# Down projection: more seven-product steps per column block, precomputed weight sums for some of them, and a new schedule for the activation forms

A Trainium2 kernel in Tile, reviewed for correctness before it was run.

## The reference

~~~python
import jax, jax.numpy as jnp
from jax import lax
import numpy as np
D_MODEL = 2048
BATCH = 1
SEQ = 256
DEPTH = 1
HEAD_DIM = 128
N_FOX = 6
N_SB = 6
N_MEM = 4
N_MEM_TOK = 256
D_FF = 5632
CONV_W = 3
BLOCK_Q = 128
N_BRANCH = 3
EPS = 1e-6
FOX_W = N_FOX * HEAD_DIM
SB_W = N_SB * HEAD_DIM
MEM_W = N_MEM * HEAD_DIM
IN_COLS = 3 * FOX_W + N_FOX + 3 * SB_W + MEM_W + N_BRANCH * D_MODEL
kernel_name = 'fox_stickbreak_memory_gated_hybrid'
def rms_norm(t, g):
    tf = t.astype(jnp.float32)
    y = tf * lax.rsqrt(jnp.mean(tf * tf, axis=-1, keepdims=True) + EPS)
    return (y * g.astype(jnp.float32)).astype(t.dtype)
def split_heads(t, n):
    b, s, _ = t.shape
    return t.reshape(b, s, n, HEAD_DIM).transpose(0, 2, 1, 3)
def merge_heads(t):
    b, h, s, d = t.shape
    return t.transpose(0, 2, 1, 3).reshape(b, s, h * d)
def to_blocks(t):
    b, h, s = t.shape[:3]
    nb = s // BLOCK_Q
    t = t.reshape((b, h, nb, BLOCK_Q) + t.shape[3:])
    return jnp.moveaxis(t, 2, 0)
def from_blocks(t):
    nb, b, h, q, d = t.shape
    return jnp.moveaxis(t, 0, 2).reshape(b, h, nb * q, d)
def forgetting_attention(q, k, v, log_f):
    s_len = q.shape[2]
    scale = HEAD_DIM ** -0.5
    c = jnp.cumsum(log_f, axis=-1)
    key_pos = jnp.arange(s_len)
    def block(args):
        q_blk, c_blk, i = args
        q_pos = i * BLOCK_Q + jnp.arange(BLOCK_Q)
        s = jnp.einsum('bhqd,bhkd->bhqk', q_blk, k).astype(jnp.float32) * scale
        s = s + c_blk[..., :, None] - c[..., None, :]
        s = jnp.where(key_pos[None, :] <= q_pos[:, None], s, -jnp.inf)
        p = jax.nn.softmax(s, axis=-1)
        return jnp.einsum('bhqk,bhkd->bhqd', p.astype(v.dtype), v)
    nb = s_len // BLOCK_Q
    out = lax.map(block, (to_blocks(q), to_blocks(c), jnp.arange(nb)))
    return from_blocks(out)
def stick_breaking_attention(q, k, v):
    s_len = q.shape[2]
    scale = HEAD_DIM ** -0.5
    key_pos = jnp.arange(s_len)
    def block(args):
        q_blk, i = args
        q_pos = i * BLOCK_Q + jnp.arange(BLOCK_Q)
        z = jnp.einsum('bhqd,bhkd->bhqk', q_blk, k).astype(jnp.float32) * scale
        before = key_pos[None, :] < q_pos[:, None]
        log_beta = jax.nn.log_sigmoid(z)
        log_1m = jnp.where(before, log_beta - z, 0.0)
        log_remain = lax.cumsum(log_1m, axis=log_1m.ndim - 1, reverse=True) - log_1m
        a = jnp.where(before, jnp.exp(log_beta + log_remain), 0.0)
        return jnp.einsum('bhqk,bhkd->bhqd', a.astype(v.dtype), v)
    nb = s_len // BLOCK_Q
    out = lax.map(block, (to_blocks(q), jnp.arange(nb)))
    return from_blocks(out)
def memory_attention(q, k, v):
    s = jnp.einsum('bhqd,bhmd->bhqm', q, k).astype(jnp.float32) * (HEAD_DIM ** -0.5)
    p = jax.nn.softmax(s, axis=-1)
    return jnp.einsum('bhqm,bhmd->bhqd', p.astype(v.dtype), v)
def causal_depthwise_conv(u, w, b):
    c = u.shape[-1]
    y = lax.conv_general_dilated(u, w[:, None, :], window_strides=(1,),
                                 padding=[(CONV_W - 1, 0)],
                                 dimension_numbers=('NWC', 'WIO', 'NWC'),
                                 feature_group_count=c)
    return y + b
def setup_inputs(seed: int = 0) -> dict:
    key = jax.random.key(seed)
    ks = jax.random.split(key, 24)
    f32 = jnp.float32
    nrm = lambda k, shape, fan_in: jax.random.normal(k, shape, f32) * (fan_in ** -0.5)
    gain = lambda k, shape: 1.0 + 0.05 * jax.random.normal(k, shape, f32)
    x = jax.random.normal(ks[0], (BATCH, SEQ, D_MODEL), f32)
    mem = jax.random.normal(ks[1], (BATCH, N_MEM_TOK, D_MODEL), f32)
    b_forget = (jnp.linspace(1.0, 6.0, N_FOX, dtype=f32)[None, :]
                + 0.1 * jax.random.normal(ks[4], (DEPTH, N_FOX), f32))
    return {
        'x': x,
        'mem': mem,
        'g_mix': gain(ks[2], (DEPTH, D_MODEL)),
        'w_in': nrm(ks[3], (DEPTH, D_MODEL, IN_COLS), D_MODEL),
        'b_forget': b_forget,
        'g_q_fox': gain(ks[5], (DEPTH, HEAD_DIM)),
        'g_k_fox': gain(ks[6], (DEPTH, HEAD_DIM)),
        'g_mem': gain(ks[7], (DEPTH, D_MODEL)),
        'w_mem_kv': nrm(ks[8], (DEPTH, D_MODEL, 2 * MEM_W), D_MODEL),
        'g_q_mem': gain(ks[9], (DEPTH, HEAD_DIM)),
        'g_k_mem': gain(ks[10], (DEPTH, HEAD_DIM)),
        'w_br_fox': nrm(ks[11], (DEPTH, FOX_W, D_MODEL), FOX_W),
        'w_br_sb': nrm(ks[12], (DEPTH, SB_W, D_MODEL), SB_W),
        'w_br_mem': nrm(ks[13], (DEPTH, MEM_W, D_MODEL), MEM_W),
        'b_gate': 0.01 * jax.random.normal(ks[14], (DEPTH, N_BRANCH, D_MODEL), f32),
        'w_out': nrm(ks[15], (DEPTH, D_MODEL, D_MODEL), D_MODEL),
        'g_ffn': gain(ks[16], (DEPTH, D_MODEL)),
        'w_up': nrm(ks[17], (DEPTH, D_MODEL, 2 * D_FF), D_MODEL),
        'conv_w': nrm(ks[18], (DEPTH, CONV_W, 2 * D_FF), CONV_W),
        'conv_b': 0.01 * jax.random.normal(ks[19], (DEPTH, 2 * D_FF), f32),
        'w_down': nrm(ks[20], (DEPTH, D_FF, D_MODEL), D_FF),
    }
def reference(x, mem, g_mix, w_in, b_forget, g_q_fox, g_k_fox, g_mem, w_mem_kv,
              g_q_mem, g_k_mem, w_br_fox, w_br_sb, w_br_mem, b_gate, w_out,
              g_ffn, w_up, conv_w, conv_b, w_down):
    b, s, _ = x.shape
    cuts = np.cumsum([FOX_W, FOX_W, FOX_W, N_FOX, SB_W, SB_W, SB_W, MEM_W]).tolist()
    for l in range(DEPTH):
        h = rms_norm(x, g_mix[l])
        proj = h @ w_in[l]
        fq, fk, fv, f_logit, sq, sk, sv, mq, gates = jnp.split(proj, cuts, axis=-1)
        qa = rms_norm(split_heads(fq, N_FOX), g_q_fox[l])
        ka = rms_norm(split_heads(fk, N_FOX), g_k_fox[l])
        va = split_heads(fv, N_FOX)
        log_f = jax.nn.log_sigmoid(f_logit.astype(jnp.float32) + b_forget[l].astype(jnp.float32))
        o_fox = merge_heads(forgetting_attention(qa, ka, va, log_f.transpose(0, 2, 1)))
        o_sb = merge_heads(stick_breaking_attention(split_heads(sq, N_SB), split_heads(sk, N_SB),
                                                    split_heads(sv, N_SB)))
        mkv = rms_norm(mem, g_mem[l]) @ w_mem_kv[l]
        mk, mv = jnp.split(mkv, 2, axis=-1)
        qm = rms_norm(split_heads(mq, N_MEM), g_q_mem[l])
        km = rms_norm(split_heads(mk, N_MEM), g_k_mem[l])
        o_mem = merge_heads(memory_attention(qm, km, split_heads(mv, N_MEM)))
        g = jax.nn.sigmoid(gates.reshape(b, s, N_BRANCH, D_MODEL) + b_gate[l])
        merged = (g[:, :, 0] * (o_fox @ w_br_fox[l])
                  + g[:, :, 1] * (o_sb @ w_br_sb[l])
                  + g[:, :, 2] * (o_mem @ w_br_mem[l]))
        x = x + merged @ w_out[l]
        h2 = rms_norm(x, g_ffn[l])
        u = causal_depthwise_conv(h2 @ w_up[l], conv_w[l], conv_b[l])
        u_gate, u_val = jnp.split(u, 2, axis=-1)
        x = x + (jax.nn.silu(u_gate) * u_val) @ w_down[l]
    return x
_drawn_inputs = setup_inputs
def setup_inputs(seed=0):
    import zlib
    import numpy as np
    out = dict(_drawn_inputs(seed))
    spreads = {}
    factors = {'g_q_fox': 6.513,
     'g_k_fox': 7.273,
     'g_mem': 8.0,
     'g_q_mem': 8.0,
     'g_k_mem': 8.0,
     'b_gate': 8.0,
     'conv_b': 29.339,
     'g_ffn': 5.923}
    for name, (base, spread) in spreads.items():
        noise = np.random.default_rng([zlib.crc32(name.encode()), seed]).standard_normal(out[name].shape)
        drawn = base * np.exp(spread * noise) if base else spread * noise
        out[name] = __import__('jax').numpy.asarray(drawn.astype(out[name].dtype))
    for name, factor in factors.items():
        out[name] = (out[name] * factor).astype(out[name].dtype)
    return out
~~~

## The kernel before

This version passed the check below.

Parts that the change does not touch are left out, as marked.

~~~python
from collections import deque
from contextlib import ExitStack
import concourse.bass as bass
import concourse.tile as tile
from concourse import mybir
from concourse.masks import make_identity
from concourse._compat import with_exitstack
F32 = mybir.dt.float32
F32R = mybir.dt.float32r
AF = mybir.ActivationFunctionType
ALU = mybir.AluOpType
AX = mybir.AxisListType
P = 128
S = 256
NT = S // P
D = 2048
KT = D // P
HD = 128
N_FOX, N_SB, N_MEM = 6, 6, 4
FOX_W, SB_W, MEM_W = N_FOX * HD, N_SB * HD, N_MEM * HD
D_FF = 5632
FT = D_FF // P
EPS = 1e-6
SCALE = HD ** -0.5
NEG = -3.0e38
C_LOGIT = 3 * FOX_W
C_SB = C_LOGIT + N_FOX
C_MQ = C_SB + 3 * SB_W
C_GATE = C_MQ + MEM_W
PIECE = 1024
WBUFS = 4
SBUFS = 4
BLOCKS = 14
WINDOW = 2
PLANS = ("eeeee" + "se" * 5 + "sse" + "s" + "eee", "e" + "se" * 3 + "sse" * 4 + "see")
AHEAD = 2
GATE_PLANS = (("e" * 8, "esesesee", "esesesee"), ("eeesesee", "esesesee", "esesesee"))
GATE_SEVENS = 3
OUT_PLANS = ("eeesesee", "eeesesee")
OUT_SEVENS = 2
NSEVEN = tuple(plan.count("s") for plan in PLANS)
@with_exitstack
def hybrid_block(
    ctx: ExitStack,
    tc: tile.TileContext,
    x: bass.AP,
    mem: bass.AP,
    g_mix: bass.AP,
    w_in: bass.AP,
    b_forget: bass.AP,
    g_q_fox: bass.AP,
    g_k_fox: bass.AP,
# ... lines 53 to 67 left out
):
    nc = tc.nc
    nc.scalar.preload_act_table_set("natural_log_exp_and_others")
    cst = ctx.enter_context(tc.tile_pool(name="cst", bufs=1))
    wp = ctx.enter_context(tc.tile_pool(name="wp", bufs=WBUFS))
    xt_pool = ctx.enter_context(tc.tile_pool(name="xt_pool", bufs=1))
    sm = ctx.enter_context(tc.tile_pool(name="sm", bufs=4))
    idle = cst.tile([P, 384], mybir.dt.bfloat16, name="idle")
    nc.vector.memset(idle, 0.0)
    sm_pad = sm.tile([P, 160], F32, tag="pad", bufs=1, name="sm_pad")
    nc.gpsimd.memset(sm_pad, 0.0)
    ppx = ctx.enter_context(ExitStack())
    pp = ppx.enter_context(tc.tile_pool(name="pp", bufs=8, space=bass.MemoryType.PSUM))
    xrs = ctx.enter_context(ExitStack())
    xrp = xrs.enter_context(tc.tile_pool(name="xrp", bufs=1, side="right", reuse_waits="tile"))
    dram = ctx.enter_context(tc.tile_pool(name="dram", bufs=1, space=bass.MemoryType.DRAM))
    pp2 = []
    def bank(name):
        if pp2:
            return two_banks(name)[:, 0]
        return pp.tile([P, 512], F32, tag="bank", name=name)
# ... lines 89 to 94 left out
    waiting, active, window = deque(), [], [WINDOW]
    def later(gen):
        waiting.append(gen)
    def tick():
        while waiting and len(active) < window[0]:
            active.append([waiting.popleft(), 0])
        for a in list(active):
            if a[1] > 0:
# ... lines 103 to 119 left out
    def piece(src, a, n, name):
        raw = wp.tile([P, PIECE], F32, tag="raw", name=f"raw_{name}")
        hi = wp.tile([P, PIECE], F32R, tag="hi", bufs=SBUFS, name=f"hi_{name}")
        lo = wp.tile([P, PIECE], F32R, tag="lo", bufs=SBUFS, name=f"lo_{name}")
        m = a * n
        load = nc.sync.dma_start(raw[:, :m].rearrange("p (a n) -> p a n", a=a), src)
        if pinned[0] or in_order[0]:
            tc.keep_in_program_order(load)
        pin(nc.scalar.copy(hi[:, :m], raw[:, :m]))
        pin(nc.vector.tensor_tensor(lo[:, :m], raw[:, :m], hi[:, :m].bitcast(F32), ALU.subtract))
# ... lines 130 to 133 left out
    def passes(o, xk, t, wh, wl, first, last):
# ... lines 135 to 138 left out
        nc.tensor.matmul(o, lhsT=xh, rhs=wl, start=False, stop=last)
    def product(x_of, w, nk, n0, n, name):
        ps = [bank(f"{name}_{t}") for t in range(NT)]
        wv = w.rearrange("(k p) n -> p k n", p=P)
        for k in range(0, nk, 2):
            a = min(2, nk - k)
            wh, wl = piece(wv[:, k : k + a, n0 : n0 + n], a, n, f"{name}_{k}")
            order = [(j, t) for j in range(a) for t in range(NT)]
            if k + a == nk:
# ... lines 148 to 155 left out
    def transposed(dst, src, g, k, name, between=None):
# ... lines 157 to 172 left out
        if between:
            low(0)
            between()
            high(1)
        else:
            high(1)
            low(0)
        low(1)
    ident = cst.tile([P, P], F32, name="ident")
    make_identity(nc, ident)
    xres = xrp.tile([P, NT, D], F32, name="xres")
    xv = x[0].rearrange("(t p) d -> p t d", p=P)
    mv = mem[0].rearrange("(t p) d -> p t d", p=P)
    memres = xt_pool.tile([P, NT, D], F32, tag="xt", name="memres")
    def load_rows(q, srcs, name):
        n = sum(r for _, r in srcs)
        rows = cst.tile([n, P], F32, name=f"rows_{name}")
# ... lines 190 to 194 left out
    def to_columns(rows, dst, name):
        n = rows.shape[0]
        ps = bank(f"cols_{name}")
        nc.tensor.transpose(ps[:, :n], rows, ident[:n, :n])
        pin(nc.vector.tensor_copy(dst, ps[:, :n]))
    tiles_of = lambda g: g.rearrange("(k p) -> k p", p=P)
    def mem_piece(k):
        pin(nc.sync.dma_start(memres[:, :, k * P : (k + 2) * P], mv[:, :, k * P : (k + 2) * P]))
    rows_mem = load_rows(nc.scalar, [(tiles_of(g_mem[0]), KT)], "mem")
    mem_piece(0)
    bfor = cst.tile([P, N_FOX], F32, name="bfor")
    ones = cst.tile([P, P], F32, name="ones")
    nc.gpsimd.memset(ones, 1.0)
    upto = cst.tile([P, P], F32, name="upto")
    nc.gpsimd.affine_select(
        upto, ones, pattern=[[1, P]], compare_op=ALU.is_ge, fill=0.0, base=0, channel_multiplier=-1
    )
    after = cst.tile([P, P], F32, name="after")
    nc.gpsimd.affine_select(
        after, ones, pattern=[[-1, P]], compare_op=ALU.is_gt, fill=0.0, base=0, channel_multiplier=1
    )
    qscale = cst.tile([P, 1], F32, name="qscale")
    nc.vector.memset(qscale, SCALE)
    keep_busy(7)
    gmem_c = cst.tile([P, KT], F32, name="gmem_c")
    to_columns(rows_mem, gmem_c, "mem")
    gmix_c = cst.tile([P, 2 * KT + 4], F32, name="gmix_c")
# ... lines 222 to 224 left out
    gh = cst.tile([P, 4], F32, name="gh")
    taps = cst.tile([P, 4, 2 * FT], F32, name="taps")
    def constants():
        rows_mix = load_rows(
            nc.gpsimd,
            [(tiles_of(g_mix[0]), KT), (tiles_of(g_ffn[0]), KT)]
            + [(g, 1) for g in (g_q_fox, g_k_fox, g_q_mem, g_k_mem)],
            "mix",
        )
        nc.gpsimd.dma_start(bfor, b_forget[0].partition_broadcast(P))
        taps_rows = block("taps_rows")[: 2 * FT, : 4 * P].rearrange("c (j p) -> c j p", p=P)
        nc.gpsimd.dma_start(taps_rows[:, :3], conv_w[0].rearrange("j (c p) -> c j p", p=P))
        nc.gpsimd.dma_start(taps_rows[:, 3], tiles_of(conv_b[0]))
        yield 3
        to_columns(rows_mix, gmix_c, "mix")
# ... lines 240 to 245 left out
    def rsqrt_mean(dst, ss, n, count, name):
        a = sm.tile([P, 16], F32, tag="nwa", name=f"nwa_{name}")
        t = sm.tile([P, 16], F32, tag="nwt", name=f"nwt_{name}")
        y = sm.tile([P, 16], F32, tag="nwy", name=f"nwy_{name}")
# ... lines 250 to 256 left out
    def square_part(ss, src, n, name):
        for t in range(NT):
            junk = sm.tile([P, 512], F32, tag="junk", bufs=2, name=f"junk_{name}_{t}_{n}")
# ... lines 260 to 264 left out
    def row_rstd(dst, ss, name):
        tot = sm.tile([P, NT], F32, tag="tot", name=f"tot_{name}")
        nc.vector.tensor_reduce(tot, ss, AX.X, ALU.add)
        rsqrt_mean(dst, tot, NT, D, name)
    rstd = cst.tile([P, NT], F32, name="rstd")
    rstd_m = cst.tile([P, NT], F32, name="rstd_m")
    rstd_f = cst.tile([P, NT], F32, name="rstd_f")
    ssm = cst.tile([P, NT, 4], F32, name="ssm")
    ssx = cst.tile([P, NT, 4], F32, name="ssx")
    ssf = cst.tile([P, NT, 4], F32, name="ssf")
    mix = ctx.enter_context(ExitStack())
    op = mix.enter_context(tc.tile_pool(name="op", bufs=1))
    bp = mix.enter_context(tc.tile_pool(name="bp", bufs=BLOCKS))
    gp = mix.enter_context(tc.tile_pool(name="gp", bufs=4))
    def block(name, dt=F32):
        return bp.tile([P, 1024], dt, tag="blk", name=name)
# ... lines 281 to 289 left out
    def norm_heads(ps, rs, name):
        y = plain_heads(ps, rs, name)
        ss = sm.tile([P, NT * 4], F32, tag="hss", name=f"hss_{name}")
        for t in range(NT):
            sq = sm.tile([P, 512], F32, tag="junk", bufs=2, name=f"sq_{name}_{t}")
# ... lines 295 to 298 left out
        r = sm.tile([P, NT * 4], F32, tag="hr", name=f"hr_{name}")
# ... lines 300 to 306 left out
    def heads_T(y, dst, gs, delay, name):
        yield delay
        for pr in range(2):
# ... lines 310 to 317 left out
            if gs[pr] is None:
                nc.vector.tensor_copy(out_v, ps)
            else:
                nc.vector.tensor_scalar(out_v, ps, gs[pr], None, ALU.mult)
            if pr == 0:
                yield
        issued.add(name)
    memT = op.tile([P, KT, 2 * S], F32R, tag="ot", name="memT")
    def x_piece(k):
        pin(nc.sync.dma_start(xres[:, :, k * P : (k + 2) * P], xv[:, :, k * P : (k + 2) * P]))
    def x_squares():
        for j in range(4):
# ... lines 330 to 351 left out
    for k in range(KT):
# ... lines 353 to 363 left out
        elif 6 <= k < 14:
            x_piece(2 * (k - 6))
        kv_part(k, 0, *kvp.pop((k, 0)))
        if k == 3:
            later(constants())
        if 5 <= k < 9:
            square_part(ssm, memres, k - 5, "m")
        if k < 7:
            transposed(memT, memres, gmem, 2 * k + 2, "mT")
        if k == 9:
            row_rstd(rstd_m, ssm, "m")
            xT = xt_pool.tile([P, KT, 2 * S], F32R, tag="xt", name="xT")
        if k >= 9:
            transposed(xT, xres, gmix, 2 * (k - 9), "xT")
        kv_part(k, 1, *kvp.pop((k, 1)))
        tick()
    pinned[0] = False
# ... lines 381 to 385 left out
    for t in range(NT):
        nc.scalar.activation(vm[:, t], kv[1][t], AF.Copy, scale=rstd_m[:, t : t + 1])
    later(x_squares())
    later(heads_T(y, kmT, (gh[:, 3:4], gh[:, 3:4]), 2, "mk"))
    proj = lambda n0, n, name: product(lambda k: xT[:, k], w_in[0], KT, n0, n, name)
    oT = op.tile([P, N_FOX + N_SB + N_MEM, 2 * S], F32R, tag="ot", name="oT")
    def softmax_rows(dst, src, name):
        nm = sm.tile([P, 1], F32, tag="nm", name=f"nm_{name}")
        nc.vector.tensor_reduce(nm, src, AX.X, ALU.max, negate=True)
        rs = sm.tile([P, 1], F32, tag="rs", name=f"rs_{name}")
# ... lines 396 to 409 left out
    gxp = gx.enter_context(tc.tile_pool(name="gx", bufs=1, side="right", reuse_waits="tile"))
    rbc = cst.tile([P, S], F32, name="rbc")
    nrstd = cst.tile([P, NT], F32, name="nrstd")
    FS3, FS1, FS2, FS4 = range(4)
    xf = [gxp.tile([P, 4, 2, P], F32R, name=f"xf{p}") for p in range(GATE_SEVENS)]
    def x_forms(p):
        flat = xT[:, 2 * p : 2 * p + 3].rearrange("p k s -> p (k s)").bitcast(F32)
        v = flat[:, :1024].rearrange("p (k l t q) -> p k l t q", k=2, l=2, t=NT)
        d = sm.tile([P, 512], F32, tag="junk", bufs=2, name=f"xd_{p}").rearrange("p (f l q) -> p f l q", f=2, l=2)
# ... lines 419 to 477 left out
    fl = cst.tile([P, NT, N_FOX], F32, name="fl")
# ... lines 479 to 483 left out
    lf = cst.tile([P, NT, N_FOX], F32, name="lf")
    ab = cst.tile([P, NT, N_FOX], F32, name="ab")
    cq = cst.tile([P, NT, N_FOX], F32, name="cq")
# ... lines 487 to 499 left out
    def fox_head(h):
# ... lines 501 to 509 left out
        A = bank(f"fa_{h}")
        B = bank(f"fb_{h}")
# ... lines 512 to 550 left out
    def sb_head(h):
# ... lines 552 to 555 left out
        Z = bank(f"z_{h}")
# ... lines 557 to 576 left out
    for h in range(N_SB):
        later(sb_head(h))
    ps = proj(C_SB + 1536, 512, "s3")
    vs[0] = rows_of(block("vs0"))
# ... lines 581 to 605 left out
    def load_1k(src, name):
        at = ring[0][turns[0] % len(ring[0])]
        turns[0] += 1
        if at == "w":
            raw = wp.tile([P, PIECE], F32, tag="raw", name=name)
        elif at == "g":
            raw = gxp.tile([P, PIECE], F32, tag="more", name=name)
        else:
            raw = block(name)
        keep(nc.sync.dma_start(raw, src))
        return raw
    def halves(src, name):
        n = src.shape[1]
        hi = wp.tile([P, PIECE], F32R, tag="hi", bufs=SBUFS, name=f"hi_{name}")
        lo = wp.tile([P, PIECE], F32R, tag="lo", bufs=SBUFS, name=f"lo_{name}")
# ... lines 621 to 631 left out
    def by_eight(p, src, X, name, first, last, A):
# ... lines 633 to 637 left out
        def use(k):
            def run():
                if first and k == 2 * p:
                    X.extend(bank(f"{name}_x{i}") for i in range(4))
                for t in range(NT):
                    for n in range(2):
                        triple(X[2 * t + n], A(k, t), w[k][n], first and k == 2 * p)
            return run
        def close():
            for t in range(NT):
                for n in range(2):
                    for k in (2 * p, 2 * p + 1):
                        triple(X[2 * t + n], A(k, t), w[k][n], last=k == 2 * p + 1)
        k0, k1 = 2 * p, 2 * p + 1
        return [(make(k0), (lambda: None) if last else use(k0)), (make(k1), close if last else use(k1))]
    def by_seven(p, src, X, Y, name, first, last, A, F):
        k0, k1 = 2 * p, 2 * p + 1
        w, raw = {}, {}
        add = lambda o, i: keep(nc.vector.tensor_tensor(o, o, i, ALU.add))
        def p0():
            raw[0] = load_1k(src(k0), f"raw_{name}_{k0}")
            (w["00"],) = halves(raw[0][:, :512], f"{name}_{k0}")
        def p1():
            raw[1] = load_1k(src(k1), f"raw_{name}_{k1}")
# ... lines 662 to 670 left out
        def u0():
            if first:
                Y.extend(bank(f"{name}_y{i}") for i in range(4))
            triple(Y[0], A(k0, 0), w["00"], first, last)
        def u1():
            triple(X[0], A(k1, 0), w["10"])
# ... lines 677 to 686 left out
    def behind(n, do):
        todo_at.setdefault(n, []).append(do)
    def gate_block(nn, b, plan, alone):
        name = f"g{nn}_{b}"
        src = lambda k: wv_in[:, k, C_GATE + b * D + nn * PIECE : C_GATE + b * D + (nn + 1) * PIECE]
        X, Y, bgs, gs = [], [], [], []
        s, ns = 0, plan.count("s")
        straight = list(range(KT // 2 - 1, ns - 1, -1))
        rs = lambda t: rstd[:, t : t + 1]
        nr = lambda t: nrstd[:, t : t + 1]
        stt = lambda o, i, r, c, op: pin(nc.vector.scalar_tensor_tensor(o, i, r, c, ALU.mult, op))
        tt = lambda o, i, c: pin(nc.vector.tensor_tensor(o, i, c, ALU.add))
        def bias():
            for n in range(2):
                n0 = nn * PIECE + n * 512
                bg = gp.tile([P, 512], F32, tag="bg", name=f"bg_{name}_{n}")
                keep(nc.sync.dma_start(bg, b_gate[0, b, n0 : n0 + 512].partition_broadcast(P)))
                bgs.append(bg)
        def gather():
            gs.extend(rows_of(block(f"{name}_{n}")) for n in range(2))
            e, f = (sm.tile([P, 512], F32, tag="junk", bufs=2, name=f"{c}_{name}") for c in "ef")
# ... lines 708 to 718 left out
        def evict():
            if not ns:
                gs.extend(rows_of(block(f"{name}_{n}")) for n in range(2))
            for t in range(NT):
                for n in range(2):
                    stt(gs[n][:, t], X[2 * t + n], rs(t), gs[n][:, t] if ns else bgs[n], ALU.add)
            gates[nn, b] = gs
        def curve(n):
            g = gates[nn, b][n]
            pin(nc.scalar.activation(g, g, AF.Sigmoid))
        for i, c in enumerate(plan):
            if c == "s":
                g_steps.extend(by_seven(s, src, X, Y, name, s == 0, s == ns - 1, x_of, xf_of))
                s += 1
                if s == ns:
                    behind(len(g_steps) - 1, lambda: later(gather()))
            else:
                g_steps.extend(by_eight(straight.pop(0), src, X, name, i == 0, i == len(plan) - 1, x_of))
            if i == 0:
                behind(len(g_steps) - 1, bias)
        assert not straight
        end = len(g_steps) - 1
        behind(end, finish)
        behind(end if alone else end + 1, evict)
        for n in range(2):
            behind(end if alone else end + (5 if ns else 13) + n, lambda n=n: curve(n))
    def run_gates():
        for prep, _ in g_steps[:AHEAD]:
            prep()
        for i, (_, use) in enumerate(g_steps):
            if i + AHEAD < len(g_steps):
                g_steps[i + AHEAD][0]()
            use()
            for f in todo_at.pop(i, []):
                f()
            tick()
# ... lines 755 to 760 left out
    def merged_fixed(acc, n):
        yield 2
        tps = []
        for pr in range(2):
            mT[2 * n + pr] = block(f"mT_{n}_{pr}", F32R).rearrange("p (j s) -> p j s", j=2)
            tps.append(bank(f"mt_{n}_{pr}"))
            for j in range(2):
                for t in range(NT):
# ... lines 769 to 798 left out
    for nn in range(2):
        for b in range(3):
            gate_block(nn, b, GATE_PLANS[nn][b], b == 2)
            if nn == 0 and b == 0:
                behind(len(g_steps) - 1, first_pin)
                behind(len(g_steps) - 1, more_raws)
        run_gates()
        pinned[0] = False
        if nn == 1:
            gx.close()
            xrs2 = ctx.enter_context(ExitStack())
            xrp2 = xrs2.enter_context(tc.tile_pool(name="xrp2", bufs=1, side="right", reuse_waits="tile"))
            xres = xrp2.tile([P, NT, D], F32, name="xagain")
            again = [slice(n * 512, (n + 1) * 512) for n in range(4)]
        for n in range(2 * nn, 2 * nn + 2):
            n0 = n * 512
            gate = [gates[nn, b][n % 2] for b in range(3)]
            acc = rows_of(block(f"acc_{n}"))
            for i, (w, k0, nk, b) in enumerate(branches):
                if nn == 1 and again:
                    c = again.pop(0)
                    nc.gpsimd.dma_start(xres[:, :, c], xv[:, :, c])
                if n == 2 and 0 < i <= OUT_SEVENS:
                    m_forms(i - 1)
                ps = product(lambda k: oT[:, k0 + k], w[0], nk, n0, 512, f"b{n}_{b}")
                for t in range(NT):
                    g = gate[b]
                    if i == 0:
                        nc.vector.tensor_tensor(acc[:, t], g[:, t], ps[t], ALU.mult)
                    else:
                        nc.vector.tensor_tensor(g[:, t], g[:, t], ps[t], ALU.mult)
                        nc.vector.tensor_tensor(acc[:, t], acc[:, t], g[:, t], ALU.add)
            later(merged_T(acc, n) if n % 2 == 0 else merged_fixed(acc, n))
    hT = xt_pool.tile([P, KT, 2 * S], F32R, tag="xt", name="hT")
    rb = sm.tile([P, 512], F32, tag="junk", bufs=2, name="rb")[:, :S].rearrange("p (t s) -> p t s", t=NT)
# ... lines 834 to 849 left out
    xkeep = [dram.tile([P, NT, 512], F32, name=f"xkeep{n}") for n in range(4)]
# ... lines 851 to 856 left out
    def out_block(nn, plan):
        name = f"o{nn}"
        src = lambda k: wv_out[:, k, nn * PIECE : (nn + 1) * PIECE]
        X, Y = [], []
        s, ns = 0, plan.count("s")
        straight = list(range(ns, KT // 2))
        xr = lambda t, n: xres[:, t, nn * PIECE + n * 512 : nn * PIECE + (n + 1) * 512]
        tt = lambda o, a, b, op=ALU.add: keep(nc.vector.tensor_tensor(o, a, b, op))
        e, f = [], []
        def part(j):
            if j == 0:
                e.append(sm.tile([P, 512], F32, tag="junk", bufs=2, name=f"e_{name}"))
                f.append(sm.tile([P, 512], F32, tag="junk", bufs=2, name=f"f_{name}"))
# ... lines 870 to 872 left out
            elif j == 1:
                tt(f[0], e[0], Y[2])
                tt(e[0], e[0], Y[3])
                tt(xr(0, 1), xr(0, 1), f[0], ALU.subtract)
            else:
                tt(xr(1, 0), xr(1, 0), e[0])
                tt(e[0], e[0], Y[2])
                tt(xr(1, 1), xr(1, 1), e[0], ALU.subtract)
        def results():
# ... lines 882 to 884 left out
            for n in range(2 * nn, 2 * nn + 2):
                nc.gpsimd.dma_start(xkeep[n], xres[:, :, n * 512 : (n + 1) * 512])
                later(hidden_T(n))
        for i, c in enumerate(plan):
            if c == "s":
                g_steps.extend(by_seven(s, src, X, Y, name, s == 0, s == ns - 1, m_of, mf_of))
                s += 1
                if s == ns:
                    for j in range(3):
                        behind(len(g_steps) - 1 + j, lambda j=j: part(j))
            else:
                g_steps.extend(by_eight(straight.pop(0), src, X, name, i == 0, i == len(plan) - 1, m_of))
        assert not straight
        behind(len(g_steps) - 1 if nn else len(g_steps), results)
    ring[0], turns[0] = "wbwbwbw", 0
    for nn in range(2):
# ... lines 901 to 907 left out
    pp2.append(pp2x.enter_context(tc.tile_pool(name="pp2", bufs=4, space=bass.MemoryType.PSUM, reuse_waits="tile")))
    def two_banks(name):
        return pp2[0].tile([P, 2, 512], F32, tag="pair", name=name)
    ff = ctx.enter_context(tc.tile_pool(name="ff", bufs=1, reuse_waits="tile"))
    aT = ff.tile([P, FT, 2 * S], F32R, name="aT")
    side = ctx.enter_context(ExitStack())
    uv = ctx.enter_context(ExitStack())
    upv = w_up[0].rearrange("(k p) n -> p k n", p=P)
    dv = w_down[0].rearrange("(k p) n -> p k n", p=P)
    cps, ys = [], {}
    def conv_pool():
        assert not waiting and not active
        xrs2.close()
        sp = side.enter_context(tc.tile_pool(name="sp", bufs=2, reuse_waits="tile"))
        cp = uv.enter_context(tc.tile_pool(name="cp", bufs=4, side="right", reuse_waits="tile"))
        us = [cp.tile([P, 2, S + 2], F32, bufs=1, name=f"u{i}") for i in range(2)]
# ... lines 924 to 926 left out
    def scratch(name):
        return sm.tile([P, 512], F32, tag="junk", bufs=2, name=name).rearrange("p (i s) -> p i s", i=2)
    def conv(ps, f, s):
        cp, us, _ = cps
        u = us[f // 2 % 2]
        taps_of = lambda j, i: taps[:, j, s * FT + f + i : s * FT + f + i + 1]
        tail = f >= FT - 4 and s == 1
        cr = scratch(f"cr_{f}_{s}")
        nc.scalar.copy(cr, ps[:, :, S:])
# ... lines 936 to 939 left out
        y = cp.tile([P, 2, S], F32, tag="y", name=f"y_{f}_{s}")
# ... lines 941 to 949 left out
        if s == 0:
            nc.scalar.activation(y, y, AF.Silu)
            ys[f] = y
        else:
            g = ys.pop(f)
            nc.vector.tensor_tensor(g, g, y, ALU.mult)
            if tail:
                yield
            a = aT[:, f : f + 2]
            nc.scalar.copy(a[:, :, :S], g)
            if tail:
                yield
            nc.vector.tensor_tensor(a[:, :, S:], g, a[:, :, :S].bitcast(F32), ALU.subtract)
            ended.append(f)
    ended = []
    made = {}
    asked = [(0, p) for p in range(NSEVEN[0])] + [(1, p) for p in range(NSEVEN[1])]
    def weight_sums(nb, p):
        n0 = nb * PIECE
        r = [
            cps[2].tile([P, 2, 512], F32, tag=f"r{j}", bufs=1 + j, name=f"r{j}_{nb}_{p}") for j in range(2)
        ]
        for j, n in ((0, 1), (0, 0), (1, 1), (1, 0)):
            tc.keep_in_program_order(
                nc.sync.dma_start(r[j][:, n], dv[:, 2 * p + j, n0 + n * 512 : n0 + (n + 1) * 512])
            )
            yield 1
        yield 1
        add = lambda o, i: tc.keep_in_program_order(nc.vector.tensor_tensor(o, o, i, ALU.add))
        add(r[0][:, 0], r[0][:, 1])
        yield 1
        add(r[1][:, 1], r[0][:, 0])
        add(r[1][:, 0], r[1][:, 1])
        T = dram.tile([P, PIECE], F32, name=f"T_{nb}_{p}")
        made[nb, p] = T
        yield 2
        nc.gpsimd.dma_start(T, r[1].rearrange("p b n -> p (b n)"))
    adding = []
    def add_on():
        for a in list(adding):
            if a[1] > 1:
                a[1] -= 1
                continue
            try:
                a[1] = next(a[0])
            except StopIteration:
                adding.remove(a)
    for f0 in range(0, FT, 4):
        for s in range(2):
            pairs = [two_banks(f"u{f0 + i}_{s}") for i in (0, 2)]
            c0 = s * D_FF + f0 * P
            if asked and f0 // 2 + s > 0:
                adding.append([weight_sums(*asked.pop(0)), 0])
            for k in range(0, KT, 2):
                hi, lo = piece(upv[:, k : k + 2, c0 : c0 + 512], 2, 512, f"u{f0}_{s}_{k}")
                for j in range(2):
                    first, last = k + j == 0, k + j == KT - 1
                    for i, part in ((0, hi), (1, hi), (0, lo), (1, lo), (2, hi), (3, hi), (2, lo), (3, lo)):
                        ps = pairs[i // 2][:, i % 2]
                        c = slice(i * P, (i + 1) * P)
                        if part is hi:
                            nc.tensor.matmul(ps, lhsT=hi[:, j, c], rhs=hT[:, k + j, :], start=first, stop=False)
                        else:
                            nc.tensor.matmul(ps[:, :S], lhsT=lo[:, j, c], rhs=hT[:, k + j, :S], start=False, stop=last)
                add_on()
                tick()
            if not cps:
                conv_pool()
            for i in (0, 2):
                later(conv(pairs[i // 2], f0 + i, s))
    assert not asked
    while adding:
        add_on()
    dn = []
    def down_pool():
        if not dn:
            assert len(cps) == 3 and len(ended) == FT // 2
            uv.close()
            side.close()
            dn.append(ctx.enter_context(tc.tile_pool(name="dn", bufs=4, side="right", reuse_waits="tile")))
# ... lines 1030 to 1033 left out
    sf = xt_pool.tile([P, 10, 3, 2, P], F32R, tag="xt", name="sf")
# ... lines 1035 to 1044 left out
    def forms(p):
        flat = aT[:, 2 * p : 2 * p + 3].rearrange("p k s -> p (k s)").bitcast(F32)
        v = flat[:, :1024].rearrange("p (k l t q) -> p k l t q", k=2, l=2, t=NT)
        d = sm.tile([P, 512], F32, tag="junk", bufs=2, name=f"fd_{p}").rearrange("p (f l q) -> p f l q", f=2, l=2)
        r = down_pool().tile([P, 512], F32, tag="fr", bufs=1, name=f"fr_{p}").rearrange("p (f q) -> p f q", f=4)
# ... lines 1050 to 1058 left out
        yield
        to = sf[:, p] if p < 10 else form_of(p, slice(0, 3))
        last = form_of(p, FS4)
        keep(nc.scalar.copy(to[:, :, 0], r[:, :3]))
        keep(nc.scalar.copy(last[:, 0], r[:, FS4]))
        yield
        keep(tt(to[:, :, 1], r[:, :3], to[:, :, 0].bitcast(F32), ALU.subtract))
        keep(tt(last[:, 1], r[:, FS4], last[:, 0].bitcast(F32), ALU.subtract))
    turn = [0]
    def buffer(name):
        turn[0] += 1
        if turn[0] > 10 and turn[0] % 3 == 0:
            return down_pool().tile([P, PIECE], F32, tag="more", bufs=2, name=name)
        return wp.tile([P, PIECE], F32, tag="raw", name=name)
    def load(src, name):
        raw = buffer(f"raw_{name}")
        keep(nc.sync.dma_start(raw, src))
        return raw
    def parts(src, name):
        n = src.shape[1]
        hi = wp.tile([P, PIECE], F32R, tag="hi", bufs=SBUFS, name=f"hi_{name}")
        lo = wp.tile([P, PIECE], F32R, tag="lo", bufs=SBUFS, name=f"lo_{name}")
        keep(nc.scalar.copy(hi[:, :n], src))
        keep(nc.vector.tensor_tensor(lo[:, :n], src, hi[:, :n].bitcast(F32), ALU.subtract))
        return [(hi[:, i : i + 512], lo[:, i : i + 512]) for i in range(0, n, 512)]
    def three(o, ah, al, w, first=False, last=False):
        nc.tensor.matmul(o, lhsT=ah, rhs=w[0], start=first, stop=False)
        nc.tensor.matmul(o, lhsT=al, rhs=w[0], start=False, stop=False)
        nc.tensor.matmul(o, lhsT=ah, rhs=w[1], start=False, stop=last)
    def a_of(k, t):
        a = aT[:, k]
        return a[:, t * P : (t + 1) * P], a[:, S + t * P : S + (t + 1) * P]
    def f_of(p, f):
        to = form_of(p, f)
        return to[:, 0], to[:, 1]
    steps = []
    def eight(p, n0, X, first, last):
        w = {}
        def make(k):
            def prep():
                w[k] = parts(load(dv[:, k, n0 : n0 + PIECE], f"d{n0}_{k}"), f"d{n0}_{k}")
            return prep
        def use(k):
            def run():
                for t in range(NT):
                    for n in range(2):
                        three(X()[t][n], *a_of(k, t), w[k][n], first and k == 2 * p)
            return run
        def close():
            for t in range(NT):
                for n in range(2):
                    for k in (2 * p, 2 * p + 1):
                        three(X()[t][n], *a_of(k, t), w[k][n], last=k == 2 * p + 1)
        k0, k1 = 2 * p, 2 * p + 1
        steps.append((make(k0), (lambda: None) if last else use(k0)))
        steps.append((make(k1), close if last else use(k1)))
    def seven(p, n0, X, Y, first, last):
        k0, k1 = 2 * p, 2 * p + 1
        name = f"{n0}_{p}"
        w, raw = {}, {}
        def p0():
            raw[0] = load(dv[:, k0, n0 : n0 + PIECE], f"s{n0}_{k0}")
            (w["00"],) = parts(raw[0][:, :512], f"s{n0}_{k0}")
        def p1():
            raw[1] = load(dv[:, k1, n0 : n0 + PIECE], f"s{n0}_{k1}")
            w["10"], w["11"] = parts(raw[1], f"s{n0}_{k1}")
        def p2():
            raw[2] = load(made[n0 // PIECE, p], f"t{name}")
            raw[3] = down_pool().tile([P, PIECE], F32, tag="t13", bufs=2, name=f"t13_{name}")
            keep(nc.vector.tensor_tensor(raw[3][:, :512], raw[0][:, :512], raw[0][:, 512:], ALU.add))
            keep(nc.vector.tensor_tensor(raw[3][:, 512:], raw[0][:, 512:], raw[1][:, 512:], ALU.add))
            w["T4"], w["T2"] = parts(raw[2], f"t42_{name}")
        def p3():
            w["T1"], w["T3"] = parts(raw[3], f"t13_{name}")
        def u0():
            three(Y()[0], *a_of(k0, 0), w["00"], first, last)
        def u1():
            three(X()[0][0], *a_of(k1, 0), w["10"])
            three(X()[0][1], *f_of(p, FS4), w["11"])
        def u2():
            three(Y()[1], *f_of(p, FS2), w["T2"], first, last)
            three(X()[1][0], *a_of(k1, 1), w["T4"])
        def u3():
            three(Y()[2], *f_of(p, FS1), w["T1"], first, last)
            three(Y()[3], *f_of(p, FS3), w["T3"], first, last)
        steps.extend(((p0, u0), (p1, u1), (p2, u2), (p3, u3)))
    xrows = {}
    def residual(nb):
        for t in range(NT):
            for n in range(2):
                xrows[nb, t, n] = down_pool().tile([P, 512], F32, tag="xr", name=f"xr_{nb}_{t}_{n}")
                nc.gpsimd.dma_start(xrows[nb, t, n], xkeep[2 * nb + n][:, t])
    def gather(nb, Y):
        yield 2
        xr = lambda t, n: xrows[nb, t, n]
        e, f = (sm.tile([P, 512], F32, tag="junk", bufs=2, name=f"{c}_{nb}") for c in "ef")
# ... lines 1155 to 1167 left out
    def start(nb):
# ... lines 1169 to 1171 left out
        else:
            pp2x.close()
            pp3 = ctx.enter_context(tc.tile_pool(name="pp3", bufs=8, space=bass.MemoryType.PSUM, reuse_waits="tile"))
            b = [pp3.tile([P, 512], F32, tag="bank", name=f"d{nb}_{i}") for i in range(8)]
# ... lines 1176 to 1178 left out
    def results(nb):
        for t in range(NT):
            for n in range(2):
                parts_ = 2 if (nb, t, n) == (1, 1, 1) else 1
                for i in range(parts_):
                    w = 512 // parts_
                    oc = slice(i * w, (i + 1) * w)
                    xc = slice(nb * PIECE + n * 512 + i * w, nb * PIECE + n * 512 + (i + 1) * w)
                    xr = xrows[nb, t, n][:, oc]
                    keep(nc.vector.tensor_tensor(xr, xr, banks[nb][0][t][n][:, oc], ALU.add))
                    (nc.scalar if nb else nc.gpsimd).dma_start(ov[:, t, xc], xr)
    formed = 0
    after_step = {}
    def at(n, do):
        after_step.setdefault(n, []).append(do)
    for nb, plan in enumerate(PLANS):
        n0 = nb * PIECE
        ns, s = plan.count("s"), 0
        X, Y = (lambda nb=nb: banks[nb][0]), (lambda nb=nb: banks[nb][1])
        straight = list(range(FT // 2 - 1, ns - 1, -1)) if nb else list(range(ns, FT // 2))
        n_done = 0
        if nb == 0:
            at(-1, lambda: start(0))
        for i, c in enumerate(plan):
            if c == "s":
                seven(s, n0, X, Y, s == 0, s == ns - 1)
                s += 1
                if s == ns:
                    at(len(steps) - 1, lambda nb=nb: later(gather(nb, banks[nb][1])))
            else:
                eight(straight.pop(0), n0, X, i == 0, i == len(plan) - 1)
                n_done += 1
                if n_done == 4:
                    at(len(steps) - 1, lambda nb=nb: residual(nb))
                if formed < ns and n_done >= 4 - 2 * nb:
                    at(len(steps) - 2, lambda p=formed: later(forms(p)))
                    formed += 1
        assert s == ns and not straight and formed >= ns
        at(len(steps) - 1, finish)
        at(len(steps) - 1, lambda nb=nb: results(nb))
        if nb == 0:
            at(len(steps) - 1, lambda: start(1))
    window[0] = 4
    for f in after_step.pop(-1):
        f()
    for prep, _ in steps[:AHEAD]:
        prep()
    for i, (_, use) in enumerate(steps):
        if i + AHEAD < len(steps):
            steps[i + AHEAD][0]()
        use()
        todo = after_step.pop(i, [])
        for f in todo:
            f()
        tick()
    finish()
_INS = [
# ... lines 1236 to 1238 left out
_OUTS = [((1, 256, 2048), 'float32')]
def kernel(**inputs):
# ... lines 1241 to 1247 left out
    for name in _INS:
        a = _np.ascontiguousarray(inputs[name])
        arrays[f"in_{name}_dram"] = a
        args.append(nc.dram_tensor(f"in_{name}_dram", a.shape, _mybir.dt.from_np(a.dtype), kind="ExternalInput").ap())
    for i, (shape, dtype) in enumerate(_OUTS):
        dt = _mybir.dt.from_np(_np.dtype(dtype))
        args.append(nc.dram_tensor(f"out_{i}_dram", shape, dt, kind="ExternalOutput").ap())
    with _tile.TileContext(nc) as tc:
        hybrid_block(tc, *args)
    r = _run(nc, [arrays], core_ids=[0])
    got = tuple(r.results[0][f"out_{i}_dram"] for i in range(len(_OUTS)))
    return got[0]
~~~

## The change

The change moves more row pairs of the down projection from eight products to seven, raising the counts from 8 and 12 to 9 and 14. For the pairs in `ALL_FOUR`, all four weight sums are formed during the up projection and parked in DRAM. The down phase then loads T1 and T3 rather than adding them on VectorE, and it skips half of the first weight row. Weight-sum jobs start every seventh tick so that 23 of them fit, and a `FORMS` table says how many activation forms to queue after each straight step, so that denser runs of seven-product steps find theirs ready.

~~~diff
--- before.py
+++ after.py
@@ -31,10 +31,12 @@
 WBUFS = 4
 SBUFS = 4
 BLOCKS = 14
 WINDOW = 2
-PLANS = ("eeeee" + "se" * 5 + "sse" + "s" + "eee", "e" + "se" * 3 + "sse" * 4 + "see")
+PLANS = ("eeeee" + "se" * 2 + "sse" * 3 + "s" + "eee", "e" + "sse" * 4 + "ssse" + "sssee")
+ALL_FOUR = {(0, 0), (0, 1), (0, 2), (0, 3)} | {(1, p) for p in range(5, 14)}
 AHEAD = 2
+FORMS = ((0, 0, 0, 1, 2, 2, 1), (0, 1))
 GATE_PLANS = (("e" * 8, "esesesee", "esesesee"), ("eeesesee", "esesesee", "esesesee"))
 GATE_SEVENS = 3
 OUT_PLANS = ("eeesesee", "eeesesee")
 OUT_SEVENS = 2
@@ -968,24 +970,28 @@
         n0 = nb * PIECE
         r = [
             cps[2].tile([P, 2, 512], F32, tag=f"r{j}", bufs=1 + j, name=f"r{j}_{nb}_{p}") for j in range(2)
         ]
-        for j, n in ((0, 1), (0, 0), (1, 1), (1, 0)):
+        for j, n in ((1, 1), (1, 0), (0, 1), (0, 0)):
             tc.keep_in_program_order(
                 nc.sync.dma_start(r[j][:, n], dv[:, 2 * p + j, n0 + n * 512 : n0 + (n + 1) * 512])
             )
             yield 1
         yield 1
         add = lambda o, i: tc.keep_in_program_order(nc.vector.tensor_tensor(o, o, i, ALU.add))
+        four = (nb, p) in ALL_FOUR
         add(r[0][:, 0], r[0][:, 1])
+        if four:
+            add(r[0][:, 1], r[1][:, 1])
         yield 1
         add(r[1][:, 1], r[0][:, 0])
         add(r[1][:, 0], r[1][:, 1])
-        T = dram.tile([P, PIECE], F32, name=f"T_{nb}_{p}")
-        made[nb, p] = T
-        yield 2
-        nc.gpsimd.dma_start(T, r[1].rearrange("p b n -> p (b n)"))
-    adding = []
+        made[nb, p] = [dram.tile([P, PIECE], F32, name=f"T{j}_{nb}_{p}") for j in range(1 + four)]
+        if four:
+            nc.gpsimd.dma_start(made[nb, p][1], r[0].rearrange("p b n -> p (b n)"))
+        yield 1
+        nc.gpsimd.dma_start(made[nb, p][0], r[1].rearrange("p b n -> p (b n)"))
+    adding, n_ticks = [], [0]
     def add_on():
         for a in list(adding):
             if a[1] > 1:
                 a[1] -= 1
@@ -997,10 +1003,8 @@
     for f0 in range(0, FT, 4):
         for s in range(2):
             pairs = [two_banks(f"u{f0 + i}_{s}") for i in (0, 2)]
             c0 = s * D_FF + f0 * P
-            if asked and f0 // 2 + s > 0:
-                adding.append([weight_sums(*asked.pop(0)), 0])
             for k in range(0, KT, 2):
                 hi, lo = piece(upv[:, k : k + 2, c0 : c0 + 512], 2, 512, f"u{f0}_{s}_{k}")
                 for j in range(2):
                     first, last = k + j == 0, k + j == KT - 1
@@ -1010,8 +1014,11 @@
                         if part is hi:
                             nc.tensor.matmul(ps, lhsT=hi[:, j, c], rhs=hT[:, k + j, :], start=first, stop=False)
                         else:
                             nc.tensor.matmul(ps[:, :S], lhsT=lo[:, j, c], rhs=hT[:, k + j, :S], start=False, stop=last)
+                n_ticks[0] += 1
+                if asked and n_ticks[0] > 8 and n_ticks[0] % 7 == 2:
+                    adding.append([weight_sums(*asked.pop(0)), 0])
                 add_on()
                 tick()
             if not cps:
                 conv_pool()
@@ -1071,9 +1078,9 @@
             return down_pool().tile([P, PIECE], F32, tag="more", bufs=2, name=name)
         return wp.tile([P, PIECE], F32, tag="raw", name=name)
     def load(src, name):
         raw = buffer(f"raw_{name}")
-        keep(nc.sync.dma_start(raw, src))
+        keep(nc.sync.dma_start(raw[:, : src.shape[1]], src))
         return raw
     def parts(src, name):
         n = src.shape[1]
         hi = wp.tile([P, PIECE], F32R, tag="hi", bufs=SBUFS, name=f"hi_{name}")
@@ -1115,19 +1122,24 @@
     def seven(p, n0, X, Y, first, last):
         k0, k1 = 2 * p, 2 * p + 1
         name = f"{n0}_{p}"
         w, raw = {}, {}
+        four = (n0 // PIECE, p) in ALL_FOUR
         def p0():
-            raw[0] = load(dv[:, k0, n0 : n0 + PIECE], f"s{n0}_{k0}")
+            n = 512 if four else PIECE
+            raw[0] = load(dv[:, k0, n0 : n0 + n], f"s{n0}_{k0}")
             (w["00"],) = parts(raw[0][:, :512], f"s{n0}_{k0}")
         def p1():
             raw[1] = load(dv[:, k1, n0 : n0 + PIECE], f"s{n0}_{k1}")
             w["10"], w["11"] = parts(raw[1], f"s{n0}_{k1}")
         def p2():
-            raw[2] = load(made[n0 // PIECE, p], f"t{name}")
+            raw[2] = load(made[n0 // PIECE, p][0], f"t{name}")
             raw[3] = down_pool().tile([P, PIECE], F32, tag="t13", bufs=2, name=f"t13_{name}")
-            keep(nc.vector.tensor_tensor(raw[3][:, :512], raw[0][:, :512], raw[0][:, 512:], ALU.add))
-            keep(nc.vector.tensor_tensor(raw[3][:, 512:], raw[0][:, 512:], raw[1][:, 512:], ALU.add))
+            if four:
+                keep(nc.sync.dma_start(raw[3], made[n0 // PIECE, p][1]))
+            else:
+                keep(nc.vector.tensor_tensor(raw[3][:, :512], raw[0][:, :512], raw[0][:, 512:], ALU.add))
+                keep(nc.vector.tensor_tensor(raw[3][:, 512:], raw[0][:, 512:], raw[1][:, 512:], ALU.add))
             w["T4"], w["T2"] = parts(raw[2], f"t42_{name}")
         def p3():
             w["T1"], w["T3"] = parts(raw[3], f"t13_{name}")
         def u0():
@@ -1209,11 +1221,12 @@
                 eight(straight.pop(0), n0, X, i == 0, i == len(plan) - 1)
                 n_done += 1
                 if n_done == 4:
                     at(len(steps) - 1, lambda nb=nb: residual(nb))
-                if formed < ns and n_done >= 4 - 2 * nb:
-                    at(len(steps) - 2, lambda p=formed: later(forms(p)))
-                    formed += 1
+                for _ in range(FORMS[nb][min(n_done, len(FORMS[nb])) - 1]):
+                    if formed < ns:
+                        at(len(steps) - 2, lambda p=formed: later(forms(p)))
+                        formed += 1
         assert s == ns and not straight and formed >= ns
         at(len(steps) - 1, finish)
         at(len(steps) - 1, lambda nb=nb: results(nb))
         if nb == 0:
~~~

## The check

The check is the build for the chip, then a run in the instruction-level simulator with its race detector on. The run must end, and the outputs must be finite and agree with the reference within bounds. The ways it can end:

A. it passes
B. a data race: two accesses to the same memory (SBUF, PSUM or DRAM) that nothing orders, a PSUM bank conflict among them
C. a semaphore race: a wait that different increments can meet, or an increment or clear that is not ordered with a wait and can change what the wait sees
D. deadlock or hang: instructions wait on each other for ever, whether the build finds the cycle, the simulator stops, or the run times out
E. NaN or inf turns up in an output or on the way
F. wrong values: finite, but they differ from the reference by more than the check allows
G. a read of memory that was never written or still holds another tile's data, or an access out of bounds
H. the build refuses the kernel: no space, an operand or instruction that the hardware rules do not allow, or a check of the builder such as low-precision accumulation
I. the chip stops the program with an error

## The review, before the run

**Plan counts.** Block 0 has 9 `s` and 13 `e`; block 1 has 14 and 8. Both total 22 = `FT // 2`. `FORMS` brings `formed` to 9 by the tenth `e` of block 0 and to 14 by the sixth `e` of block 1, so the asserts hold. The tightest form in block 0 is p=8. It is queued at the first step of the `e` before its `s`, the same distance the old plan gave p=7.

**Weight-sum jobs.** There are 11·2·8 = 176 ticks, and starts fall at 9, 16, …, 163 for the 23 jobs, so `assert not asked` holds. `conv_pool()` runs after tick 8, so `cps[2]` exists. A job started at tick t loads r1 at t and t+1, loads r0 at t+2 and t+3, adds at t+5 and t+6, and stores r1 at t+7. The next job first writes r0 at t+9, after every access to the old r0 has been written. One r0 slot and two r1 slots suffice.

**Sums.** `add(r[0][:, 1], r[1][:, 1])` comes after T1 has consumed B01 and before `r[1][:, 1]` becomes T2. So r0 = [T1, T3] and r1 = [T4, T2], which matches the `parts` unpacking. In `p0`, a `four` pair never reads columns 512 and up of `raw[0]`. Tile tracks the DRAM tiles from writer to reader.

**Load buffers.** At most three raw tiles are live across p0 to p2, against four `raw` slots plus `more`. `t13` is filled in p2 and consumed in p3, with two slots. `hi` and `lo` lifetimes are unchanged. PSUM start and stop flags still follow `first` and `last`.

**Forms storage.** p now reaches 13, and `form_of` is not shown. The descending `straight` order in block 1 suggests that p≥10 reuses spent parts of `aT`, which would extend to 13. This is a smaller doubt.

**The forms schedule: least trust.** `r` in `forms` is allocated with `tag="fr", bufs=1`. The generator has three stages:
- A writes `r`.
- B copies `r` on ScalarE under `keep`.
- C subtracts from `r` under `keep`.

Previously one form was queued per `e`. Consecutive `e` steps are two ticks apart, so the old form's C was emitted in the same tick as, and just before, the next form's A. One slot was exactly enough.

`FORMS[0]` now queues two forms after the same step at `n_done` 5 and 6. With `window[0] = 4`, `tick()` admits both and advances them together. Steps 0–9 are the first five `e`, so forms 1 and 2 are queued at step 8:
- tick 8: A1, A2
- tick 9: B1, B2 (ScalarE, kept)
- step 10: prep of step 12 (`p2` of the first `s`) emits kept `hi` on ScalarE, then kept `lo` on VectorE
- tick 10: C1, C2 (kept)

A2's first write needs the single `fr` slot, which is free only after C1. If A is kept on the same engine as C, then C1 stands behind A2 and the cycle is immediate.

If A is not kept, a longer cycle remains with `tt` on VectorE. C1 is kept behind `lo`, `lo` needs `hi`, `hi` is kept behind B2, and B2 needs A2. Tile may move other ready work around a blocked write, but the kept instructions remove that freedom. The second pair, at `n_done` 6, repeats the pattern.

An escape would need `keep` to be only a preference, or `tt` to run on another engine with A unpinned. The visible code suggests neither.

**Numerics.** T1 and T3 are the same fp32 sums as before. Five more seven-product pairs (3 in total for the new counts: 1 in block 0, 2 in block 1) add little error.

Chances: A 20%, B 1%, C 1%, D 69%, E 1%, F 2%, G 2%, H 4%, I 0%.

Forecast: D

## The result

The version deadlocked.

~~~text
DeadlockException: Deadlock detected!
Tile xr_1_0_0_13060 (needed by I-13061, InstDMACopy from kernel.py::1162) is waiting for a slot of tag 'xr' of pool 'dn' (bufs=4); all of that tag's slots are held by xr_0_0_0_11744, xr_0_0_1_11746, xr_0_1_0_11748, xr_0_1_1_11750.
Tile fr_2_11782 (needed by I-11785, InstTensorTensor from kernel.py::1063) is waiting for a slot of tag 'fr' of pool 'dn' (bufs=1); all of that tag's slots are held by fr_1_11775.
Tile raw_t0_1_11913 (needed by I-11914, InstDMACopy from kernel.py::1082) is waiting for a slot of tag 'more' of pool 'dn' (bufs=2); all of that tag's slots are held by raw_d0_29_11847, raw_s0_1_11788.
If the tiles on a line above must be live at the same time, raise bufs= for their tag or give some of them another tag.
  line 1268, in kernel: with _tile.TileContext(nc) as tc:
~~~

## The repair

A later version passed the same check. Against the failing version:

~~~diff
--- before.py
+++ after.py
@@ -29,19 +29,18 @@
 C_GATE = C_MQ + MEM_W
 PIECE = 1024
 WBUFS = 4
 SBUFS = 4
 BLOCKS = 14
 WINDOW = 2
 PLANS = ("eeeee" + "se" * 2 + "sse" * 3 + "s" + "eee", "e" + "sse" * 4 + "ssse" + "sssee")
 ALL_FOUR = {(0, 0), (0, 1), (0, 2), (0, 3)} | {(1, p) for p in range(5, 14)}
 AHEAD = 2
-FORMS = ((0, 0, 0, 1, 2, 2, 1), (0, 1))
 GATE_PLANS = (("e" * 8, "esesesee", "esesesee"), ("eeesesee", "esesesee", "esesesee"))
 GATE_SEVENS = 3
 OUT_PLANS = ("eeesesee", "eeesesee")
 OUT_SEVENS = 2
 NSEVEN = tuple(plan.count("s") for plan in PLANS)
 @with_exitstack
 def hybrid_block(
     ctx: ExitStack,
     tc: tile.TileContext,
@@ -1216,22 +1215,25 @@
                 seven(s, n0, X, Y, s == 0, s == ns - 1)
                 s += 1
                 if s == ns:
                     at(len(steps) - 1, lambda nb=nb: later(gather(nb, banks[nb][1])))
             else:
                 eight(straight.pop(0), n0, X, i == 0, i == len(plan) - 1)
                 n_done += 1
                 if n_done == 4:
                     at(len(steps) - 1, lambda nb=nb: residual(nb))
-                for _ in range(FORMS[nb][min(n_done, len(FORMS[nb])) - 1]):
-                    if formed < ns:
-                        at(len(steps) - 2, lambda p=formed: later(forms(p)))
-                        formed += 1
+                if nb == 0 and n_done == 4:
+                    for p in range(ns):
+                        at(len(steps) - 2 + 5 * p, lambda p=p: later(forms(p)))
+                    formed = ns
+                elif nb == 1 and formed < ns and n_done >= 2:
+                    at(len(steps) - 2, lambda p=formed: later(forms(p)))
+                    formed += 1
         assert s == ns and not straight and formed >= ns
         at(len(steps) - 1, finish)
         at(len(steps) - 1, lambda nb=nb: results(nb))
         if nb == 0:
             at(len(steps) - 1, lambda: start(1))
     window[0] = 4
     for f in after_step.pop(-1):
         f()
     for prep, _ in steps[:AHEAD]:
~~~

## Which parts matter

Each of these was run through the same check:

- only the part of the repair at lines 1225 to 1228 (from `for _ in range(FORMS[nb][min(n_done, len(FORMS[nb])) - 1]):`) of the failing version: passed the check

## Why

**The lines.** The fault is in the new queueing loop:

`for _ in range(FORMS[nb][min(n_done, len(FORMS[nb])) - 1]):`

`FORMS[0]` is `(0, 0, 0, 1, 2, 2, 1)`, so the fifth and sixth straight steps of block 0 each queue two forms at one step. Each form takes `r` with `tag="fr", bufs=1`.

**The order in code.** Block 0 opens with five `e`, which are steps 0 to 9. Form 0 is queued at step 6, and forms 1 and 2 are both queued at step 8. `window[0] = 4` lets `tick()` admit both. By the visible `yield`s a form opens by writing `r`, then copies it on ScalarE one tick later, and makes its last reads (`ALU.subtract`) one tick after that.

- Tick 8: form 0's last reads, form 1's first write of `fr`, form 2's first write of `fr`.
- Trip 9 prep: `p1` of the first `s`, which loads and splits `raw_s0_1`.
- Tick 9: the ScalarE copies of forms 1 and 2.
- Tick 10: the last reads of form 1, then of form 2.

The holder's tile `fr_1` is first written before the waiter's, but its last reads stand after the waiter's first write. Form 2 waits for form 1's slot. That slot is freed only by instructions written later, under `keep`. The tile numbers agree with this count: `fr_1_11775`, `fr_2_11782`, then `raw_s0_1_11788`.

**The link that closes the cycle.** The waiting I-11785 is an InstTensorTensor at line 1063, inside the left-out part of `forms`. Whether it is kept, and on which engine, cannot be read. The message favours its being kept on the engine of the later subtracts. `raw_s0_1` is still held, and pair (0, 0) is in `ALL_FOUR`, so its only readers are the copy and subtract of trip 9's prep. Those come after form 2's write and before any later stage of forms 1 and 2. The load of `raw_d0_29` comes later still and did get a slot, so the blockage did not stop the sync queue.

**The other two lines are consequences.**
- `raw_t0_1` is the 18th call of `buffer`, so it takes a `more` slot. Its holders are calls 12 and 15, and their reads precede it in code but are stuck.
- `xr_1_0_0` belongs to `residual(1)`. Its holders are released by `results(0)`, which is also earlier in code.

**Why the earlier version passed.** It queued one form per `e`, and `e` steps are at least two ticks apart. The older form's last reads then came, at the closest, just before the next form's first write in the same tick, and otherwise in an earlier tick.

**The repair.** It queues block 0's forms with `at(len(steps) - 2 + 5 * p, lambda p=p: later(forms(p)))`, at steps 6, 11, …, 46. Each form has finished two ticks after it starts, so no second `fr` tile is asked for early. Each is also complete before its `s` needs it: form 8 ends at tick 48, and its first use is step 53. The run of this part alone passed, so it decides. It cures the fault, because the order that formed the cycle is no longer written.

Deleting `FORMS` only removes an unused name. The block 1 branch gives the same queueing as `FORMS[1] = (0, 1)` did. The weight-sum changes, `ALL_FOUR` and the new plans are untouched by the repair.

Raising `bufs` for `fr` to 2 would follow the tool's hint. It is not run, and whether pool `dn` has the space is not shown.

## On a chip

The exception is raised while the TileContext is left, so no program reaches a chip. If the same order were issued by hand, with the waiting write and the later releasing read both on VectorE, it would hang there too, because the Trainium skill's "TensorE: Matmul & The Clock Gate" describes that engine's queue as strict FIFO; this is not run.

## The review in hindsight

The review named the cause and the right letter. The deciding step was to set `bufs=1` of tag `fr` against the lifetime of one form in ticks, and to see that two forms queued at step 8 put "A1, A2" ahead of "C1, C2" in code.

It left two ways open for the cycle to close. The message favours its first: "If A is kept on the same engine as C, then C1 stands behind A2 and the cycle is immediate." The longer route through `hi` and `lo` starts from the ScalarE copies of tick 9. It does not explain why `raw_s0_1`, read in the prep before that tick, was still held.

One small flaw lies elsewhere. "Five more seven-product pairs (3 in total for the new counts: 1 in block 0, 2 in block 1)" contradicts itself. The plans go from 8 to 9 and from 12 to 14, so three pairs were added. The forecast does not rest on it.

## What to carry to other kernels

When a change alters how often or how densely staged work is queued, count how many instances overlap and compare that with `bufs` of every tag one instance holds across its stages. With one slot, check that the last read of the old tile is written before the first write of the next. Where instructions are kept in program order, the scheduler may be unable to move the releasing read forward. In a message with several waits, look for the one whose holder is released later in code than the waiter; the others may only be queued behind it.
